# A change to a kernel

A Trainium2 kernel in raw Bass. Each change is traced through the code before it is run; then its result is given, and at the end why.

## The inputs

From the reference program:

~~~python
D_MODEL = 1024
BATCH = 1
SEQ = 256
DEPTH = 1
CHUNK = 64
POOL_GROUPS = 4
POOL_WINDOWS = (2, 4, 8, 16)
POOL_WIDTH = D_MODEL // 2
POOL_GROUP_DIM = POOL_WIDTH // POOL_GROUPS
SB_HEAD_DIM = 64
SB_HEADS = D_MODEL // 128
SB_WIDTH = SB_HEADS * SB_HEAD_DIM
SB_BLOCK = 128
MEM_LEN = 256
X_HEADS = 4
X_HEAD_DIM = D_MODEL // 16
X_WIDTH = X_HEADS * X_HEAD_DIM
N_BRANCHES = 3
D_FF = -(-8 * D_MODEL // (3 * 256)) * 256
RMS_EPS = 1e-6
IN_WIDTH = POOL_WIDTH + 3 * SB_WIDTH + X_WIDTH + N_BRANCHES * D_MODEL
HEAD_DIM = 64
MOBA_HEADS = 8
MOBA_BLOCK = 256
MOBA_TOPK = 3
DSA_HEADS = 8
DSA_MAX_TOPK = 256
IDX_HEADS = 8
IDX_DIM = 64
N_GROUPS = 4
EXPERTS_PER_GROUP = 8
N_EXPERTS = N_GROUPS * EXPERTS_PER_GROUP
EXPERT_TOPK = 2
EXPERT_FF = 512
DISPATCH_BLOCK = 256
Q_CHUNK = 128
ROPE_THETA = 10000.0
NEG = -1e30
MOBA_WIDTH = MOBA_HEADS * HEAD_DIM
DSA_WIDTH = DSA_HEADS * HEAD_DIM
IDX_SCALE = (IDX_HEADS * IDX_DIM) ** -0.5
IN_COLS = sum(IN_SIZES)
def setup_inputs(seed=0):
    out = dict(first_inputs(seed))
    for name, value in second_inputs(seed + 1).items():
        if name != "x":
            out[name + "_2"] = value
    return out
def setup_inputs(seed=0):
    import zlib
    import numpy as np
    out = dict(_drawn_inputs(seed))
    spreads = {}
    factors = {'pool_scale': 2.792,
     'norm_mem': 6.942,
     'norm_ffn_post': 3.063,
     'g_mix_2': 4.26,
     'g_ffn_2': 4.033,
     'b_group_2': 8.0,
     'b_expert_2': 16.01,
     'g_final_2': 8.093}
    for name, (base, spread) in spreads.items():
        noise = np.random.default_rng([zlib.crc32(name.encode()), seed]).standard_normal(out[name].shape)
        drawn = base * np.exp(spread * noise) if base else spread * noise
        out[name] = __import__('jax').numpy.asarray(drawn.astype(out[name].dtype))
    for name, factor in factors.items():
        out[name] = (out[name] * factor).astype(out[name].dtype)
    return out
~~~

## The kernel

This version passes the check below. Parts that the changes do not touch are left out, as marked.

~~~python
import numpy as np
import concourse.bass as bass
from concourse import mybir
F32 = mybir.dt.float32
F32R = mybir.dt.float32r
I32 = mybir.dt.int32
ACT = mybir.ActivationFunctionType
ALU = mybir.AluOpType
AX = mybir.AxisListType
P = 128
T = 256
TB = T // P
D = 1024
KC = D // P
# ... lines 15 to 19 left out
UC = 256
# ... lines 21 to 25 left out
GROUPS, PER_GROUP = 4, 8
EXPERTS = GROUPS * PER_GROUP
EFF = 512
SLOTS = 32
QUAD = 4
WINDOWS = (2, 4, 8, 16)
CAUSAL = P + T
TABLE = {}
# ... lines 34 to 77 left out
def unit_plan(a):
    units = []
    def add(name, w, c0, kc=KC, cols=UC, k0=0, **more):
# ... lines 81 to 210 left out
def layers_kernel(nc, a, table, windows, out):
# ... lines 212 to 234 left out
    o_at = at
# ... lines 236 to 239 left out
    gain_rows = [put(f"gain_row{i}", [P, D], F32) for i in range(2)]
# ... lines 241 to 243 left out
    ones = put("ones", [P, P], F32)
    stat = put("stat", [P, 8, 8], F32)
    sq_part = put("sq_part", [P, TB, 4], F32)
# ... lines 247 to 254 left out
    def const(name):
        lo, hi = TABLE[name]
        return tab[:, lo:hi]
    ident = const("ident")
    temp_at = arena_at + 4 * SLOT_B
    temp_end = arena_at + 12 * SLOT_B
    where = temp_at
# ... lines 262 to 291 left out
    where = heads_end
# ... lines 293 to 299 left out
    assert where == arena_at + 10 * SLOT_B
# ... lines 301 to 303 left out
    n3 = nc.alloc_sbuf_tensor_at("n3", [P, TB, D], F32, offset=o_at)
    assert TABLE["sin"][1] - TABLE["later"][0] == TB * D
    n3g = nc.alloc_sbuf_tensor_at("n3g", [P, TB, KC, P], F32, offset=tab_at + 4 * TABLE["later"][0])
    n3T = nc.alloc_sbuf_tensor_at("n3T", [P, KC, T], F32, offset=o_at + 8192)
    mo = split_at + 4 * SLOT_B
    def moe(name, shape, dt=F32, where=None):
        nonlocal mo
        size = -(-4 * int(np.prod(shape[1:])) // 32) * 32
        if where is None:
            where = mo
            mo += size
        assert mo <= split_end, name
        return nc.alloc_sbuf_tensor_at(name, shape, dt, offset=where)
    assert o_end - o_at >= 16384 + 4096
    y_quad = moe("y_quad", [P, D], where=o_at + 16384)
    logits = moe("logits", [P, TB, 36])
    exp_in = moe("exp_in", [P, TB, 36])
    exp_out = moe("exp_out", [P, TB, 36])
    masked_e = moe("masked_e", [P, TB, EXPERTS + 6])
    left_e = moe("left_e", [P, TB, EXPERTS + 6])
    top2 = moe("top2", [P, TB, 8])
    pick_g = moe("pick_g", [P, TB, GROUPS])
    r_s = moe("r_s", [P, 16, TB])
    chosen = moe("chosen", [P, TB, EXPERTS])
    gate_e = moe("gate_e", [P, TB, EXPERTS])
    rank = moe("rank", [P, TB, EXPERTS])
# ... lines 330 to 336 stand in the diff
    hid_T = moe("hid_T", [P, P])
    ps = nc.alloc_psum_tensor("ps", [P, 8, 512], F32)
    bank_of, bank_before = {}, {}
    turn, last_in = 0, {}
    for u, x in enumerate(units):
        if x["form"] == "F":
            continue
        bank = {"g": 0, "u": 1}.get(x["name"], turn % 2)
# ... lines 345 to 353 left out
    def sem(name):
        return nc.alloc_semaphore(name)
    landed = [sem(f"unit_landed{i}") for i in range(3)]
    hi_ready, lo_ready = sem("w_hi_ready"), sem("w_lo_ready")
    unit_done = sem("unit_done")
    out_act, out_dve = sem("unit_out_act"), sem("unit_out_dve")
    in_mem, in_rows, in_ident, in_table, in_win, in_mix = (
        sem(f"in_{n}") for n in ("mem", "rows", "ident", "table", "windows", "mix"))
    in_x = [sem("in_x0"), sem("in_x1")]
    in_gain = [sem("in_gain0"), sem("in_gain1")]
    h_ready, sq_ready, y_half, sq_half = sem("h_ready"), sem("sq_part_ready"), sem("ffn_y_half"), sem("ffn_sq_half")
    row_done, f_ready, xh_ready, x_ready = sem("rstd_row_done"), sem("x_f_ready"), sem("x_hi_ready"), sem("x_ready")
    half_ready, sig_ready = sem("minus_half_ready"), sem("gate_sigmoid")
    row_kept, gate2_scaled = sem("row_kept"), sem("gate2_scaled")
    gate_out, up_out = sem("ffn_gate_out"), sem("ffn_up_out")
    sum_ready, sum_hi, n3_ready = sem("merge_sum_ready"), sem("merge_hi"), sem("n3_ready")
    hg_ready, route_T, route_out = sem("hg_ready"), sem("route_T"), sem("route_out")
    vec_T = sem("vec_T")
    sq_done, mean_done, root_done, norm_T = (sem(n) for n in ("sq_done", "mean_done", "rstd_done", "norm_T"))
    pool_w, pool_mixed, pool_p, pool_out = (sem(n) for n in ("pool_w", "pool_mixed", "pool_p", "pool_out"))
    z_done, prep_done, exp_done, mid_ready, mid_done, expo_ready, a_done, right_ready, o_done, pair_out = (
        sem(n) for n in ("z_done", "prep_done", "exp_done", "mid_ready", "mid_done", "expo_ready", "a_done",
                         "right_ready", "o_done", "pair_out"))
    merged_ready = sem("merged_ready")
    act_hi, act_ready = sem("ffn_act_hi"), sem("ffn_act_ready")
    rot_done, rope_done, wi_T = sem("rot_done"), sem("rope_done"), sem("wi_out")
    ix_z, ix_relu, ix_acc = sem("index_z"), sem("index_relu"), sem("index_acc")
    act_chain, dve_chain = sem("act_chain"), sem("dve_chain")
    ones_ready = sem("ones_ready")
    in_route, count_done = sem("in_route"), sem("count_done")
    logit_done, route_sel, rank_done, passes_ready = (sem(n) for n in ("logit_done", "route_sel", "rank_done",
                                                                       "passes_ready"))
    landed_w = [[sem(f"{parity}_w{n}") for n in (1, 3, 2)] for parity in ("even", "odd")]
    first_half = [sem(f"first_half_w{n}") for n in (1, 3, 2)]
    in_third3 = [sem(f"third_w{n}_in") for n in (1, 3, 2)]
    route_in, route_exp = sem("route_in"), sem("route_exp")
    xg_part, hot_part, slot_moved = sem("xg_part"), sem("hot_part"), sem("slot_moved")
# ... lines 391 to 400 stand in the diff
        return sum((x["name"] in BY_VECTOR) == vector for x in units[:u + 1] if x["form"] != "F")
    def wait_out(eng, u):
        if units[u]["name"] in BY_VECTOR:
            eng.wait_ge(out_dve, outs(u, True))
        else:
            eng.wait_ge(out_act, outs(u, False))
    def kind(k):
        return "sb" if k < 8 else "x" if k < 12 else "moba" if k < 20 else "dsa"
# ... lines 409 to 422 left out
    norm_event, post_event, moe_event, last_event = (0, 1, 3, 5), (2, 4), 6, 7
# ... lines 424 to 433 left out
    def _(sp):
        def load(u):
            if u >= 3:
                sp.wait_ge(lo_ready, u - 2)
            kc, cols = units[u]["kc"], units[u]["cols"]
            dst = ring[:, u % 3, 0:kc * cols].rearrange("p (c n) -> p c n", c=kc)
            for c0, c1, src in units[u]["src"]:
                sp.dma_start(dst[:, :, c0:c1], src).then_inc(landed[u % 3], 16)
        for tb in range(TB):
            sp.dma_start(h[:, tb, :], a["x"][0, P * tb:P * tb + P, :]).then_inc(in_x[tb], 16)
        load(0)
        sp.wait_ge(in_rows, 80)
        load(1)
        sp.dma_start(mem_tok[:, :, :], a["mem"][0].rearrange("(b p) n -> p b n", p=P)).then_inc(in_mem, 16)
# ... lines 448 to 451 left out
        with sp.Fori(2, NF - 1) as i:
            addresses = [sp.snap(i * UC), sp.snap(i * UC + FF), sp.snap(i * 2 - 2)]
            freed = [sp.snap(i * 3 + (S2 - 3 + j - 2)) for j in range(3)]
            for j in range(3):
                s = (S2 + j) % 3
                sp.wait_ge(lo_ready, freed[j])
# ... lines 458 to 463 left out
                sp.dma_start(dst, src).then_inc(landed[s], 16)
# ... lines 465 to 467 left out
        def expert_load(e, places, which, landing):
            src = sources[which][:, bass.ds(e, 1), :, :].rearrange("p e c n -> p (e c) n")
            sp.dma_start(places[which], src).then_inc(landing, 16)
        def half_load(which, half):
            n = (KC, KC, 4)[which] // 2
            part = slice(n * half, n * half + n)
            landing = (first_half, landed_w[1])[half][which]
            sp.dma_start(odd_w[which][:, part, :], sources[which][:, 0, part, :]).then_inc(landing, 16)
        for u in range(S2 + 3 * (NF - 2), U):
            if u == second_merge + 2:
                sp.wait_ge(o_done, 20)
# ... lines 479 to 481 left out
            elif u >= out20:
                if u == out20:
                    sp.wait_ge(o_done, 28)
                which, half = divmod(u - out20, 2)
                half_load(1 + which, half)
            load(u)
        sp.wait_ge(merged_ready, 8)
        expert_load(1, even_w, 0, landed_w[0][0])
        sp.wait_ge(lo_ready, U)
        expert_load(1, even_w, 1, landed_w[0][1])
        expert_load(1, even_w, 2, landed_w[0][2])
        sp.wait_ge(unit_done, U)
        for which in range(3):
            expert_load(2, third_w, which, in_third3[which])
        for which in range(3):
            sp.wait_ge((e_w1, e_up, e_y)[which], 1)
            expert_load(3, odd_w, which, landed_w[1][which])
        def stream(pass_, lo_pair):
            with sp.Fori(lo_pair, EXPERTS // 2) as i:
                for odd in range(2):
                    e = sp.snap(i * 2 + odd)
                    used = sp.snap(i * 2 + (pass_ * EXPERTS + odd - 1))
                    for which in range(3):
                        sp.wait_ge((e_w1, e_up, e_y)[which], used)
                        expert_load(e, (even_w, odd_w)[odd], which, landed_w[odd][which])
        stream(0, 2)
        sp.wait_ge(passes_ready, 1)
        n_pass = sp.value_load(passes_i[0:1, 0:1], min_val=1, max_val=T // SLOTS)
        with sp.If(n_pass > 1):
            with sp.Fori(1, n_pass) as again:
# ... lines 512 to 518 stand in the diff
    def _(pool):
        nc.gpsimd.memset(minus_half[:, :], -0.5).then_inc(half_ready, 1)
        pool.wait_ge(half_ready, 1)
        def row_load(i, v):
            pool.dma_start(gain_rows[i][:, :], v.partition_broadcast(P)).then_inc(in_gain[i], 16)
        def inverse_root(n):
            pool.wait_ge(mean_done, n + 1)
            nc.gpsimd.tensor_tensor(stat[:, n, 6:8], stat[:, n, 2:4], minus_half[:, :], ALU.pow)\
                .then_inc(root_done, 1)
        rest = TABLE["ident"][1]
# ... lines 529 to 533 left out
        def add_up(layer):
            g, n, u0 = ((gates, 8, first["merge"]), (gates2, 8, second_merge))[layer]
            for j in range(4):
                for b in (1, 2)[:2 - layer]:
                    u = u0 + (4 + 2 * j + b - 1 if layer == 0 else 4 + j)
                    total = g[:, 2 * j:2 * j + 2, :].rearrange("p a b -> p (a b)")
                    part = g[:, n * b + 2 * j:n * b + 2 * j + 2, :].rearrange("p a b -> p (a b)")
                    pool.wait_ge(out_dve, outs(u, True))
                    done = (2 * j + b if layer == 0 else 8 + j + 1)
                    nc.gpsimd.tensor_tensor(total, total, part, ALU.add).then_inc(sum_ready, 1)
                    pool.wait_ge(sum_ready, done)
        row_load(0, a["norm_mix_post"][0])
        row_load(1, a["norm_ffn_post"][0])
        for c0, n, w, b in ((0, GROUPS, "w_group_2", "b_group_2"), (GROUPS, EXPERTS, "w_expert_2", "b_expert_2")):
# ... lines 548 to 557 left out
        for j in range(8):
# ... lines 559 to 561 left out
            part = gates2[:, 2 * j:2 * j + 2, :]
# ... lines 563 to 568 left out
    def _(pe):
        mm = nc.tensor.matmul
# ... lines 571 to 574 left out
        def unit(u):
            x = units[u]
            kc, cols, s = x["kc"], x["cols"], u % 3
# ... lines 578 to 592 left out
        def dense(x, bank, hi, lo, part_ready=None):
            kc, cols = x["kc"], x["cols"]
# ... lines 595 to 649 left out
        def row(n):
            pe.wait_ge(root_done, norm_event[n] + 1)
            for tb in range(TB):
                scale = stat[:, norm_event[n], 6 + tb:7 + tb].to_broadcast([P, P])
# ... lines 654 to 664 left out
        def norm(n):
# ... lines 666 to 676 left out
            if n == 0:
                pe.wait_ge(in_rows, 80)
                nc.tensor.transpose(ps[:, 7, 0:36], rows[:, :], ident[0:36, 0:36]).then_inc(vec_T, 1)
# ... lines 680 to 741 left out
        for step, *arg in plan:
# ... lines 743 to 805 left out
            elif step == "rope":
# ... lines 807 to 811 left out
                mm(ps[:, 7, 0:n], const("rotate"), prob_b[r % 2][:, 0:n], start=True, stop=True)\
                    .then_inc(rot_done, 1)
            elif step == "index":
                pe.wait_ge(rope_done, 3)
                for i in (arg[0], arg[0] + 1):
# ... lines 817 to 820 left out
                    mm(ps[:, bank, 0:P], q[:, 0:P], kk[:, 0:P], start=True, stop=True)
                    mm(ps[:, bank, P:CAUSAL], q[:, P:T], kk, start=True, stop=True).then_inc(ix_z, 1)
            elif step == "route":
# ... lines 824 to 827 left out
                for tb in range(TB):
                    for c in range(2):
                        last = nc.tensor.transpose(ps[:, 2 + r, T * c + P * tb:T * c + P * tb + P],
                                                   n3[:, tb, UC * r + P * c:UC * r + P * c + P], ident)
                last.then_inc(route_T, 1)
            elif step == "memory":
                if arg[0] == 0:
                    row(1)
            elif step in ("finish", "topk", "select", "sigmoid"):
                pass
# ... lines 838 to 851 stand in the diff
            if not looped:
                pe.wait_ge(n3_ready, 2)
# ... lines 854 to 866 stand in the diff
                if looped:
                    places, landing = (even_w, odd_w)[e % 2], landed_w[e % 2]
                    arrived = pe.snap(q * 32 + 8 * (e + e % 2))
                else:
                    places = (odd_w, even_w, third_w, odd_w)[e]
                    landing = (landed_w[1], landed_w[0], in_third3, landed_w[1])[e]
                    arrived = (16, 16, 16, 32)[e]
                done = pe.snap(e0 + e) if looped else e
                for n in range(2):
                    if not looped and e == 0:
                        pe.wait_ge(first_half[n], 16)
# ... lines 878 to 887 stand in the diff
                pe.wait_ge(e_hidT, done + 1)
                for b in range(4):
                    for g in range(4):
                        last = mm(ps[SLOTS * g:SLOTS * g + SLOTS, 7, 0:UC],
# ... lines 892 to 905 stand in the diff
        with pe.Fori(1, n_pass * (EXPERTS // QUAD)) as q:
            quad_body(q)
    @block.scalar
    def _(act):
        chain = [0]
        fn = nc.scalar.activation
        def link(ins):
            chain[0] += 1
            ins.then_inc(act_chain, 1)
            act.wait_ge(act_chain, chain[0])
        nc.scalar.add_instruction(mybir.InstLoadActFuncSet(act_func_set_id=EXP_AND_LN, ins=[], outs=[],
                                                           name=nc.get_next_instruction_name()))
        act.dma_start(ident, table[:, 0:P]).then_inc(in_ident, 16)
# ... lines 919 to 929 left out
        def split_one(u):
            x = units[u]
            n = x["kc"] * x["cols"]
# ... lines 933 to 935 left out
            fn(w_hi[:, u % 3, 0:n], ring[:, u % 3, 0:n], ACT.Copy).then_inc(hi_ready, 1)
        def split_ffn(i, j):
# ... lines 938 to 943 left out
            fn(w_hi[:, s, :], ring[:, s, :], ACT.Copy).then_inc(hi_ready, 1)
        copies = {"mk": mk, "q": q1, "k": k1, "xq": xq}
        tokens = {"mv": mv, "p": p_tok, "v": v1, "vb": vb, "va": va}
        def evacuate(u):
# ... lines 948 to 951 left out
            if name in copies:
                scale = 0.125 if name in ("q", "xq") else 1.0
                dst = copies[name][:, 2 * j:2 * j + 2, :].rearrange("p a b -> p (a b)")
                fn(dst, full, ACT.Copy, scale=scale).then_inc(out_act, 1)
            elif name in tokens:
# ... lines 957 to 960 left out
                else:
                    for tb in range(TB):
                        ins = fn(dst[:, tb, UC * j:UC * j + UC], full[:, UC * tb:UC * tb + UC], ACT.Copy,
                                 scale=stat[:, norm_event[3], 6 + tb:7 + tb])
                        link(ins) if tb == 0 else ins.then_inc(out_act, 1)
            elif name in ("gate", "gate2"):
                dst = (gates if name == "gate" else gates2)[:, 2 * j:2 * j + 2, :]
                fn(dst.rearrange("p a b -> p (a b)"), full, ACT.Copy).then_inc(out_act, 1)
            elif name == "kiwi":
                act.wait_ge(sq_done, 4)
                link(fn(score_b[0][0:8, 0:T], full[0:8, T:2 * T], ACT.Copy, scale=512.0 ** -0.5))
                fn(prob_b[0][:, 0:T], full[:, 0:T], ACT.Copy).then_inc(out_act, 1)
            elif name in ROPED:
# ... lines 974 to 976 left out
                fn(prob_b[r % 2][:, :], full, ACT.Copy).then_inc(out_act, 1)
            else:
                raise ValueError(name)
        def squares(event, src, ready, junk=junk):
            for tb in range(TB):
                ready(tb)
                ins = fn(junk[:, :], src[:, tb, :], ACT.Square, accum_out=stat[:, event, tb:tb + 1])
                link(ins) if tb == 0 else ins.then_inc(sq_done, 1)
        def norm_hi(n, g):
            act.wait_ge(f_ready, 4 * n + g + 1)
            fn((x_hi, o_hi)[n][:, 2 * g:2 * g + 2, :].rearrange("p a b -> p (a b)"),
               x_f[:, 2 * g:2 * g + 2, :].rearrange("p a b -> p (a b)"), ACT.Copy).then_inc(xh_ready, 1)
        def column_squares(src, j, count, junk=junk):
            for tb in range(TB):
                ins = fn(junk[:, 0:UC], src(tb), ACT.Square, accum_out=sq_part[:, tb, j:j + 1])
                link(ins) if tb == 0 else ins.then_inc(sq_ready, 1)
            act.wait_ge(sq_ready, count)
        def scores(k):
            s = k % 2
            if kind(k) == "sb":
# ... lines 997 to 1001 left out
                fn(score_b[s][:, 0:CAUSAL], score_b[s][:, 0:CAUSAL], ACT.Ln, bias=1.0).then_inc(exp_done, 1)
            else:
                act.wait_ge(prep_done, k - 7)
                scale = 1.0 if kind(k) == "x" else 0.125
                c = (0, T, 2 * T) if kind(k) == "x" else (0, P, CAUSAL)
                src = ps[:, 4 + s, :] if kind(k) == "x" else score_b[s]
                for tb in range(TB):
                    ins = fn(prob_b[s][:, c[tb]:c[tb + 1]], src[:, c[tb]:c[tb + 1]], ACT.Exp,
                             bias=softmax[:, 8 * s + tb:8 * s + tb + 1], scale=scale,
                             accum_out=softmax[:, 8 * s + 2 + tb:8 * s + 3 + tb])
                    link(ins) if tb == 0 else ins.then_inc(exp_done, 1)
        def middle(k):
            if k >= 12:
                act.wait_ge(mid_done, k + 1)
                fn(right_b[k % 2][:, 0:CAUSAL], ps[:, (6, 2)[k % 2], 0:CAUSAL], ACT.Copy).then_inc(right_ready, 1)
            if kind(k) == "sb":
                act.wait_ge(expo_ready, k + 1)
                fn(right_b[k % 2][:, 0:CAUSAL], expo_b[k % 2][:, 0:CAUSAL], ACT.Exp).then_inc(a_done, 1)
        used = 0
        for step, *arg in plan:
            if step == "norm" and arg[0] == 0:
                squares(norm_event[0], h, lambda tb: act.wait_ge(in_x[tb], 16))
# ... lines 1024 to 1033 left out
            elif step == "residual":
                if arg[0] == 1:
                    act.wait_ge(unit_done, G0 + 3 * NF)
                    for tb in range(TB):
                        if tb:
                            act.wait_ge(y_half, 2)
                        for half in range(2):
                            fn(junk[:, 0:512], ps[:, 4 + 2 * tb + half, :], ACT.Square,
                               accum_out=sq_part[:, tb, half:half + 1]).then_inc(sq_half, 1)
                            act.wait_ge(sq_half, 2 * tb + half + 1)
# ... lines 1044 to 1046 left out
                for g in range(4):
                    act.wait_ge(norm_T, 4 * n + g + 1)
                    for c in (2 * g, 2 * g + 1):
                        ins = fn(x_hi[:, c, :], ps[:, 2 + g, T * (c % 2):T * (c % 2) + T], ACT.Copy,
                                 scale=vec[:, gain_at[n] + c:gain_at[n] + c + 1])
                    ins.then_inc(xh_ready, 1)
# ... lines 1053 to 1074 left out
            elif step == "sigmoid":
# ... lines 1076 to 1079 left out
                for b, j in arg[1]:
                    part = g[:, 8 * b + 2 * j:8 * b + 2 * j + 2, :].rearrange("p a b -> p (a b)")
                    fn(part, part, ACT.Sigmoid).then_inc(sig_ready, 1)
            elif step == "finish":
# ... lines 1084 to 1086 left out
                fn(x_hi[:, 2 * j:2 * j + 2, :].rearrange("p a b -> p (a b)"),
                   g[:, 2 * j:2 * j + 2, :].rearrange("p a b -> p (a b)"), ACT.Copy).then_inc(sum_hi, 1)
            elif step == "row":
                pass
            elif step == "pool_window":
                act.wait_ge(pool_w, 1)
                for b in range(2):
                    ins = fn(mixed[:, 2 * b:2 * b + 2, :].rearrange("p a b -> p (a b)"), ps[:, 6 + b, :], ACT.Copy)
                    link(ins) if b == 0 else ins.then_inc(pool_mixed, 1)
# ... lines 1096 to 1100 left out
            elif step == "index":
                for i in (arg[0], arg[0] + 1):
# ... lines 1103 to 1105 left out
                    fn(score_b[i % 2][:, 0:CAUSAL], ps[:, 4 + i % 2, 0:CAUSAL], ACT.Relu).then_inc(ix_relu, 1)
            elif step == "ffn":
                def gate(i):
                    act.wait_ge(gate_out, i + 1)
                    fn(silu_g[:, :], silu_g[:, :], ACT.Silu).then_inc(out_act, 1)
# ... lines 1111 to 1121 left out
                used = G0 + 3 * NF
        act.wait_ge(root_done, moe_event + 1)
        for tb in range(TB):
            fn(n3g[:, tb, :, :], n3[:, tb, :].rearrange("t (p c) -> t c p", c=KC), ACT.Copy,
               scale=stat[:, moe_event, 6 + tb:7 + tb]).then_inc(n3_ready, 1)
        act.wait_ge(route_in, 1)
        fn(exp_out[:, :, :].rearrange("p a b -> p (a b)"), exp_in[:, :, :].rearrange("p a b -> p (a b)"), ACT.Exp)\
            .then_inc(route_exp, 1)
# ... lines 1130 to 1152 stand in the diff
        v = nc.vector
        def link(ins):
            chain[0] += 1
            ins.then_inc(dve_chain, 1)
            dve.wait_ge(dve_chain, chain[0])
        next_split = [0]
        def split(u):
            while next_split[0] <= min(u, U - 1):
                split_one(next_split[0])
                next_split[0] += 1
        def split_one(u):
            n = units[u]["kc"] * units[u]["cols"]
# ... lines 1165 to 1175 left out
        def flat(x):
            return x.rearrange("p a b -> p (a b)")
        def mean_square(event):
            v.tensor_scalar(stat[:, event, 2:4], stat[:, event, 0:2], 1.0 / D, EPS, ALU.mult, ALU.add)\
                .then_inc(mean_done, 1)
        def gather_squares(event, n):
            link(v.tensor_reduce(stat[:, event, 0:2], sq_part[:, :, 0:n], AX.X, ALU.add))
            mean_square(event)
            dve.wait_ge(root_done, event + 1)
        def take_row(n):
            dve.wait_ge(row_done, n + 1)
            ins = v.tensor_copy(rstd_row[:, :], ps[:, 6 if n < 2 else 2, 0:T])
            if n < 3:
                link(ins)
            else:
                ins.then_inc(row_kept, 1)
                dve.wait_ge(row_kept, 1)
        def norm_full(n, g):
            dve.wait_ge(norm_T, 4 * n + g + 1)
            for c in (2 * g, 2 * g + 1):
                gain = vec[:, gain_at[n] + c:gain_at[n] + c + 1]
                ins = v.scalar_tensor_tensor(x_f[:, c, :], ps[:, 2 + g, T * (c % 2):T * (c % 2) + T], gain,
                                             rstd_row[:, :], ALU.mult, ALU.mult)
                link(ins) if c % 2 == 0 else ins.then_inc(f_ready, 1)
        def norm_lo(n, g):
            dve.wait_ge(xh_ready, 4 * n + g + 1)
            part = slice(2 * g, 2 * g + 2)
# ... lines 1203 to 1208 left out
        def post(n):
# ... lines 1210 to 1212 left out
            else:
                dve.wait_ge(unit_done, G0 + 3 * NF)
                dve.wait_ge(in_gain[1], 16)
                for i, tb in enumerate((1, 0)):
                    if i:
                        dve.wait_ge(sq_half, 2)
                    for half in range(2):
                        v.tensor_tensor(y_tok[:, tb, 512 * half:512 * half + 512], ps[:, 4 + 2 * tb + half, :],
                                        gain_rows[1][:, 512 * half:512 * half + 512], ALU.mult).then_inc(y_half, 1)
# ... lines 1222 to 1224 left out
            def low(g):
                dve.wait_ge(xh_ready, 4 * (n + 2) + g + 1)
                for c in (2 * g, 2 * g + 1):
                    at_c = gain_at[n + 2] + c
                    ins = v.scalar_tensor_tensor(x_lo[:, c, :], ps[:, 2 + g, T * (c % 2):T * (c % 2) + T],
                                                 vec[:, at_c:at_c + 1], x_hi[:, c, :].bitcast(F32), ALU.mult,
                                                 ALU.subtract)
                ins.then_inc(x_ready, 1)
            for g in range(6):
                if g < 4:
                    cols = slice(UC * g, UC * g + UC)
                    for tb in range(TB):
                        v.scalar_tensor_tensor(h[:, tb, cols], y_tok[:, tb, cols],
                                               stat[:, post_event[n], 6 + tb:7 + tb], h[:, tb, cols], ALU.mult,
                                               ALU.add).then_inc(h_ready, 1)
                if g >= 2:
                    low(g - 2)
            dve.wait_ge(sq_done, n + 3)
            mean_square(norm_event[n + 2])
        columns = ((0, P), (P, CAUSAL))
        def maxima(k):
            kd, z, s = kind(k), ps[:, 4 + k % 2, :], k % 2
            dve.wait_ge(z_done, k + 1)
            if kd != "sb":
# ... lines 1249 to 1251 left out
                else:
                    hide = const("hide") if kd == "moba" else score[:, :]
                    for tb, (c0, c1) in enumerate(columns):
                        link(v.tensor_tensor_reduce(out=score_b[s][:, c0:c1], in0=z[:, c0:c1],
                                                    in1=hide[:, c0:c1], scale=1.0, scalar=-3e38, op0=ALU.add,
                                                    op1=ALU.max,
                                                    accum_out=softmax[:, 8 * s + 4 + tb:8 * s + 5 + tb]))
                v.tensor_scalar(softmax[:, 8 * s:8 * s + 2], softmax[:, 8 * s + 4:8 * s + 6],
                                -1.0 if kd == "x" else -0.125, None, ALU.mult).then_inc(prep_done, 1)
# ... lines 1261 to 1275 left out
        def weights(k):
            kd, z, s = kind(k), ps[:, 4 + k % 2, :], k % 2
            dve.wait_ge(exp_done, k + 1)
            if kd == "sb":
# ... lines 1280 to 1282 left out
                v.tensor_tensor(soft, soft, const("keep"), ALU.mult).then_inc(mid_ready, 1)
            else:
                cut = (0, T, 2 * T) if kd == "x" else (0, P, CAUSAL)
                link(v.reciprocal(softmax[:, 8 * s + 6:8 * s + 8], softmax[:, 8 * s + 2:8 * s + 4]))
                for tb in range(TB):
                    part = prob_b[s][:, cut[tb]:cut[tb + 1]]
                    ins = v.tensor_scalar(part, part, softmax[:, 8 * s + 6 + tb:8 * s + 7 + tb], None, ALU.mult)
                    link(ins) if tb == 0 else ins.then_inc(mid_ready, 1)
        def keep_past(k):
            if kind(k) == "sb":
                dve.wait_ge(a_done, k + 1)
                right = right_b[k % 2][:, 0:CAUSAL]
                v.tensor_tensor(right, right, const("keep"), ALU.mult).then_inc(right_ready, 1)
        def merge(u):
# ... lines 1297 to 1300 left out
            part = flat(g[:, n * b + 2 * j:n * b + 2 * j + 2, :])
            v.tensor_tensor(part, part, ps[:, bank_of[u], :], ALU.mult).then_inc(out_dve, 1)
        def finish(j, layer):
            count = 4 * layer + j + 1
            dve.wait_ge(sum_hi, count)
            v.tensor_tensor(flat(x_lo[:, 2 * j:2 * j + 2, :]), flat((gates, gates2)[layer][:, 2 * j:2 * j + 2, :]),
                            flat(x_hi[:, 2 * j:2 * j + 2, :]).bitcast(F32), ALU.subtract).then_inc(merged_ready, 1)
        roped = {"qi": qi, "kb": kb, "qb": qb, "ka": ka, "qa": qa}
        def rope(r, u):
# ... lines 1310 to 1316 left out
            v.tensor_tensor(dst, expo_b[s][:, 0:n], right_b[s][:, 0:n], ALU.add).then_inc(rope_done, 1)
        def ffn():
            def gate(i, done):
                dve.wait_ge(unit_done, done)
                if not (isinstance(i, int) and i == 0):
                    dve.wait_ge(act_hi, i)
                v.tensor_tensor(halves(silu_g[:, :]), halves(ps[:, 0, :]), row_twice, ALU.mult).then_inc(gate_out, 1)
# ... lines 1324 to 1354 left out
        v.memset(ones[:, :], 1.0).then_inc(ones_ready, 1)
        dve.wait_ge(ones_ready, 1)
        used = 0
        for step, *arg in plan:
            if step == "norm" and arg[0] == 0:
                dve.wait_ge(sq_done, 1)
# ... lines 1361 to 1372 left out
            elif step == "memory":
                g = arg[0]
                if g < 0:
                    dve.wait_ge(sq_done, 2)
# ... lines 1377 to 1398 left out
            elif step == "unit":
# ... lines 1400 to 1418 left out
                elif units[u]["name"] == "out2":
                    j = units[u]["j"]
                    dve.wait_ge(unit_done, u + 1)
                    part = h[:, :, UC * j:UC * j + UC]
# ... lines 1423 to 1428 left out
                    v.tensor_tensor(n3[:, :, UC * j:UC * j + UC], part, gain, ALU.mult).then_inc(hg_ready, 1)
            elif step == "pool_mix":
                dve.wait_ge(pool_p, 1)
                for g in range(4):
# ... lines 1433 to 1435 left out
                    ins = v.scalar_tensor_tensor(o_lo[:, g, :], src, gain, o_hi[:, g, :].bitcast(F32), ALU.mult,
                                                 ALU.subtract)
                    link(ins) if g < 3 else ins.then_inc(pool_out, 1)
# ... lines 1439 to 1454 left out
            elif step == "route":
                r = arg[0]
                dve.wait_ge(route_T, r + 1)
                v.tensor_copy(flat(n3T[:, 2 * r:2 * r + 2, :]), ps[:, 2 + r, :]).then_inc(route_out, 1)
            elif step == "rope":
                rope(*arg)
            elif step == "index":
                for i in (arg[0], arg[0] + 1):
                    dve.wait_ge(ix_relu, i + 1)
                    for tb, (c0, c1) in enumerate(columns):
                        w, src = index_w[:, tb, i:i + 1], score_b[i % 2][:, c0:c1]
                        if i == 0:
                            ins = v.tensor_scalar(score[:, c0:c1], src, w, None, ALU.mult)
                        else:
                            ins = v.scalar_tensor_tensor(score[:, c0:c1], src, w, score[:, c0:c1], ALU.mult, ALU.add)
                        link(ins) if tb == 0 else ins.then_inc(ix_acc, 1)
# ... lines 1471 to 1477 left out
            elif step == "select":
                link(v.tensor_scalar(score[:, :], work[:, :], TAKEN / 2, NEG, ALU.is_gt, ALU.mult))
                link(v.tensor_tensor(score[:, :], score[:, :], const("hide"), ALU.add))
        dve.wait_ge(hg_ready, 4)
        v.memset(masked_e[:, :, EXPERTS:], PAD)
        v.memset(top2[:, :, :], PAD)
        link(v.tensor_scalar(slot_no[:, :], const("slot"), 1.0, None, ALU.add))
# ... lines 1485 to 1488 left out
        for tb in range(TB):
            link(v.scalar_tensor_tensor(logits[:, tb, :], ps[:, 6 + tb, 0:36], stat[:, moe_event, 6 + tb:7 + tb],
                                        b_route[:, :], ALU.mult, ALU.add))
# ... lines 1492 to 1495 left out
        gmax, place, gsum, _, _, total, share = (r_s[:, i, :] for i in range(7))
        lg, le = logits[:, :, 0:GROUPS], logits[:, :, GROUPS:36]
        link(v.tensor_reduce(gmax, lg, AX.X, ALU.max))
        tt(pick_g[:, :, :], lg, wide(gmax, GROUPS), ALU.is_equal)
        tt(pick_g[:, :, :], pick_g[:, :, :], const("revg").unsqueeze(1).to_broadcast([P, TB, GROUPS]), ALU.mult)
        link(v.tensor_reduce(place, pick_g[:, :, :], AX.X, ALU.max))
        tt(pick_g[:, :, :], pick_g[:, :, :], wide(place, GROUPS), ALU.is_equal)
        link(v.tensor_scalar(pick_g[:, :, :], pick_g[:, :, :], 1.0, -NEG, ALU.subtract, ALU.mult))
        own = pick_g[:, :, :].unsqueeze(3).to_broadcast([P, TB, GROUPS, PER_GROUP])
        real = masked_e[:, :, 0:EXPERTS]
        tt(real.rearrange("p b (g e) -> p b g e", g=GROUPS), le.rearrange("p b (g e) -> p b g e", g=GROUPS), own,
           ALU.add)
        for tb in range(TB):
            link(v.max(best8[:, tb, :], masked_e[:, tb, 0:EXPERTS]))
        link(v.tensor_copy(top2[:, :, 0:2], best8[:, :, 0:2]))
        for tb in range(TB):
            link(v.match_replace(left_e[:, tb, :], top2[:, tb, :], masked_e[:, tb, :], TAKEN))
        v.tensor_scalar(chosen[:, :, :], left_e[:, :, 0:EXPERTS], TAKEN / 2 + PAD / 2, None, ALU.is_lt)\
            .then_inc(route_sel, 1)
        dve.wait_ge(route_sel, 1)
        tt(exp_in[:, :, 0:GROUPS], lg, wide(gmax, GROUPS), ALU.subtract)
# ... lines 1517 to 1523 stand in the diff
            link(v.tensor_reduce(gsum, exp_out[:, :, 0:GROUPS], AX.X, ALU.add))
            link(v.reciprocal(gsum, gsum))
            link(v.tensor_reduce(total, exp_out[:, :, GROUPS:36], AX.X, ALU.add))
            link(v.reciprocal(total, total))
            tt(gate_e[:, :, :], exp_out[:, :, GROUPS:36], wide(total, EXPERTS), ALU.mult)
            tt(gate_e[:, :, :], gate_e[:, :, :], chosen[:, :, :], ALU.mult)
            link(v.tensor_reduce(share, gate_e[:, :, :], AX.X, ALU.add))
            link(v.reciprocal(share, share))
            tt(share, share, gsum, ALU.mult)
# ... lines 1533 to 1539 stand in the diff
            dve.wait_ge(passes_ready, 1)
        def quad_body(q, i, again=None):
            looped = not isinstance(q, int)
            e0 = dve.snap(q * QUAD) if looped else 0
            at_e = dve.snap(i * QUAD) if looped else i * QUAD
            slots = slot_no[:, :].unsqueeze(1).to_broadcast([P, QUAD, SLOTS])
            if again is not None:
                dve.wait_ge(slot_moved, again)
            for tb in range(TB):
                mine = rank[:, tb, bass.ds(at_e, QUAD)].unsqueeze(2).to_broadcast([P, QUAD, SLOTS])
                hot = one_hot[:, tb, :].rearrange("p (e s) -> p e s", e=QUAD)
                v.tensor_tensor(hot, slots, mine, ALU.is_equal).then_inc(hot_part, 1)
                dve.wait_ge(hot_part, q * 2 + (tb + 1))
            if not looped:
                gate_weights()
            for tb in range(TB):
                hot = one_hot[:, tb, :].rearrange("p (e s) -> p e s", e=QUAD)
                gate = gate_e[:, tb, bass.ds(at_e, QUAD)].unsqueeze(2).to_broadcast([P, QUAD, SLOTS])
                ins = v.tensor_tensor(gated_hot[:, tb, :].rearrange("p (e s) -> p e s", e=QUAD), hot, gate, ALU.mult)
            ins.then_inc(hot_ready, 1)
# ... lines 1560 to 1586 stand in the diff
        n_pass = dve.value_load(passes_i[0:1, 0:1], min_val=1, max_val=T // SLOTS)
        with dve.If(n_pass > 1):
            with dve.Fori(1, n_pass) as again:
                v.tensor_scalar(slot_no[:, :], slot_no[:, :], float(SLOTS), None, ALU.add).then_inc(slot_moved, 1)
                with dve.Fori(0, EXPERTS // QUAD) as i:
# ... lines 1592 to 1605 stand in the diff
        "w_in_2", "w_proj_a_2", "w_proj_b_2", "w_out_2", "g_ffn_2", "w_group_2", "b_group_2", "w_expert_2",
        "b_expert_2", "w1_2", "w3_2", "w2_2", "g_final_2"]
def kernel(**inputs):
    import concourse.bacc as bacc
    from concourse.bass_utils import run_bass_kernel_spmd
    nc = bacc.Bacc("TRN2", target_bir_lowering=False, num_devices=1)
    arrays, aps = {}, {}
    for name in _INS:
# ... lines 1614 to 1623 left out
~~~

## The check

Each version is built for the chip and then run in the instruction-level simulator with its race detector on. The run must end, and the outputs must be finite and agree with the reference within bounds. A version can fail by a data race, a semaphore race, a deadlock, NaN or inf, wrong values, a read of memory that it has not written, or a refusal by the build. The simulator fills memory that was never written with NaN and refuses most reads of bytes that still belong to an earlier tile.

## Change 1, to the kernel above

~~~diff
--- before.py
+++ after.py
@@ -330,7 +330,8 @@
     slot_no = moe("slot_no", [P, SLOTS])
     one_hot = moe("one_hot", [P, TB, P])
     gated_hot = moe("gated_hot", [P, TB, P])
-    gate_T = moe("gate_T", [P, T])
+    gate_T = moe("gate_T", [P, QUAD, T], where=o_at + 16384)
+    y_part = moe("y_part", [P, 2, UC])
     xg = moe("xg", [P, KC, P])
     silu_e = moe("silu_e", [P, P])
     hid = moe("hid", [P, P])
@@ -391,10 +392,13 @@
     hot_ready, xg_done, xg_ready, gt_done, gt_ready = (sem(n) for n in ("hot_ready", "xg_done", "xg_ready",
                                                                         "gt_done", "gt_ready"))
     e_w1 = sem("e_w1")
-    e_up, e_silu, e_hid, e_hidT, e_y, e_yA, e_yD = (sem(n) for n in (
-        "e_up", "e_silu", "e_hid", "e_hidT", "e_y", "e_y_act", "e_y_dve"))
-    comb_done, comb_added = sem("comb_done"), [sem("comb_added0"), sem("comb_added1")]
-    fin_ready, fin_out = sem("final_ready"), sem("final_out")
+    e_up, e_silu, e_hid, e_hidT, e_y, e_yA = (sem(n) for n in (
+        "e_up", "e_silu", "e_hid", "e_hidT", "e_y", "e_y_act"))
+    gt_rest = sem("gt_rest")
+    sq_low, gain_high, sq_all = sem("final_sq_low"), sem("final_gain_high"), sem("final_sq_all")
+    comb_done = sem("comb_done")
+    fin_gain, fin_out = sem("final_gain"), sem("final_out")
+    fin_ready = [sem("final_ready0"), sem("final_ready1")]
     def landings(u):
         return 16 * sum(len(units[v]["src"]) for v in range(u % 3, u + 1, 3))
     def outs(u, vector):
@@ -512,7 +516,7 @@
                 stream(again, 0)
             sp.nop()
         for tb in range(TB):
-            sp.wait_ge(fin_ready, tb + 1)
+            sp.wait_ge(fin_ready[tb], 1)
             sp.dma_start(out[0, P * tb:P * tb + P, :], n3[:, tb, :]).then_inc(fin_out, 16)
         sp.wait_ge(fin_out, 32)
     @block.gpsimd
@@ -838,14 +842,17 @@
             else:
                 raise ValueError(step)
         route_logits(3)
-        for _ in range(16):
-            mm(ps[:, 2, 0:P], ones[:, :], ident, start=True, stop=True)
+        for g in range(4):
+            mm(ps[:, g, :].rearrange("p (a b) -> p a b", a=TB), ident, h[:, :, UC * g:UC * g + UC], start=True,
+               stop=True)
+        for _ in range(8):
+            mm(ps[:, 7, P:2 * P], ones[:, :], ident, start=True, stop=True)
         pe.wait_ge(route_sel, 1)
-        mm(ps[:, 1, 0:2 * EXPERTS], const("before"), chosen[:, :, :].rearrange("p b e -> p (b e)"), start=True,
+        mm(ps[:, 4, 0:2 * EXPERTS], const("before"), chosen[:, :, :].rearrange("p b e -> p (b e)"), start=True,
            stop=False)
-        mm(ps[:, 1, EXPERTS:2 * EXPERTS], ones[:, :], chosen[:, 0, :], start=False, stop=True).then_inc(rank_done, 1)
-        mm(ps[:, 5, 0:EXPERTS], ones[:, :], chosen[:, 0, :], start=True, stop=False)
-        mm(ps[:, 5, 0:EXPERTS], ones[:, :], chosen[:, 1, :], start=False, stop=True).then_inc(count_done, 1)
+        mm(ps[:, 4, EXPERTS:2 * EXPERTS], ones[:, :], chosen[:, 0, :], start=False, stop=True).then_inc(rank_done, 1)
+        mm(ps[:, 6, 0:EXPERTS], ones[:, :], chosen[:, 0, :], start=True, stop=False)
+        mm(ps[:, 6, 0:EXPERTS], ones[:, :], chosen[:, 1, :], start=False, stop=True).then_inc(count_done, 1)
         def quad_body(q):
             looped = not isinstance(q, int)
             e0 = pe.snap(q * QUAD) if looped else 0
@@ -854,13 +861,30 @@
             pe.wait_ge(hot_part, q * 2 + 2)
             for c in range(KC):
                 for tb in range(TB):
-                    last = mm(ps[:, 2 + c // 4, P * (c % 4):P * (c % 4) + P], n3g[:, tb, c, :],
+                    last = mm(ps[:, 4 + c // 4, P * (c % 4):P * (c % 4) + P], n3g[:, tb, c, :],
                               one_hot[:, tb, :], start=tb == 0, stop=tb == 1)
             last.then_inc(xg_done, 1)
-            pe.wait_ge(hot_ready, q + 1)
-            for tb in range(TB):
-                last = nc.tensor.transpose(ps[:, 0, P * tb:P * tb + P], gated_hot[:, tb, :], ident)
-            last.then_inc(gt_done, 1)
+            def spread_gates():
+                pe.wait_ge(hot_ready, q + 1)
+                for e in range(QUAD):
+                    for tb in range(TB):
+                        at_e = T * (e % 2) + P * tb
+                        for g in range(4):
+                            last = mm(ps[SLOTS * g:SLOTS * g + SLOTS, 4 + e // 2, at_e:at_e + P],
+                                      gated_hot[:, tb, SLOTS * e:SLOTS * e + SLOTS], ident, start=True, stop=True,
+                                      tile_position=(0, SLOTS * g))
+                last.then_inc(gt_done, 1)
+            def add_to_tokens(e):
+                if e == 0:
+                    pe.wait_ge(gt_ready, q + 1)
+                    pe.wait_ge(gt_rest, q + 1)
+                pe.wait_ge(e_yA, pe.snap(e0 + (e + 1)) if looped else e + 1)
+                for tb in range(TB):
+                    for g in range(4):
+                        part = slice(SLOTS * g, SLOTS * g + SLOTS)
+                        last = mm(ps[:, g, T * tb:T * tb + T], gate_T[part, e, P * tb:P * tb + P], y_part[part, e % 2, :],
+                                  start=False, stop=True, tile_position=(SLOTS * g, 0), skip_group_check=True)
+                last.then_inc(comb_done, 1)
             pe.wait_ge(xg_part, q + 1)
             pe.wait_ge(xg_ready, q + 1)
             for e in range(QUAD):
@@ -878,10 +902,14 @@
                     pe.wait_ge(landing[n], arrived)
                     for c in range(KC):
                         for g in range(4):
-                            last = mm(ps[SLOTS * g:SLOTS * g + SLOTS, 4 + e % 2, P * n:P * n + P],
+                            last = mm(ps[SLOTS * g:SLOTS * g + SLOTS, 6, P * n:P * n + P],
                                       xg[:, c, SLOTS * e:SLOTS * e + SLOTS], places[n][:, c, P * g:P * g + P],
                                       start=c == 0, stop=c == KC - 1, tile_position=(0, SLOTS * g))
                     last.then_inc((e_w1, e_up)[n], 1)
+                if e == 0:
+                    spread_gates()
+                else:
+                    add_to_tokens(e - 1)
                 if not looped and e == 0:
                     pe.wait_ge(first_half[2], 16)
                 pe.wait_ge(landing[2], arrived)
@@ -892,14 +920,7 @@
                                   hid_T[:, SLOTS * b:SLOTS * b + SLOTS], places[2][:, b, UC * g:UC * g + UC],
                                   start=b == 0, stop=b == 3, tile_position=(0, SLOTS * g))
                 last.then_inc(e_y, 1)
-            pe.wait_ge(gt_ready, q + 1)
-            pe.wait_ge(e_yA, e0 * 2 + 2 * QUAD)
-            pe.wait_ge(e_yD, e0 * 2 + 2 * QUAD)
-            for tb in range(TB):
-                for half in range(2):
-                    last = mm(ps[:, 2 * tb + half, :], gate_T[:, P * tb:P * tb + P],
-                              y_quad[:, 512 * half:512 * half + 512], start=True, stop=True)
-                last.then_inc(comb_done, 1)
+            add_to_tokens(QUAD - 1)
         quad_body(0)
         pe.wait_ge(passes_ready, 1)
         n_pass = pe.value_load(passes_i[0:1, 0:1], min_val=1, max_val=T // SLOTS)
@@ -1130,23 +1151,31 @@
         def quad_body(q):
             e0 = act.snap(q * QUAD) if not isinstance(q, int) else 0
             act.wait_ge(xg_done, q + 1)
-            fn(xg[:, 0:4, :].rearrange("p a b -> p (a b)"), ps[:, 2, :], ACT.Copy).then_inc(xg_part, 1)
-            act.wait_ge(gt_done, q + 1)
-            fn(gate_T[:, :], ps[:, 0, 0:T], ACT.Copy).then_inc(gt_ready, 1)
+            fn(xg[:, 0:4, :].rearrange("p a b -> p (a b)"), ps[:, 4, :], ACT.Copy).then_inc(xg_part, 1)
             for e in range(QUAD):
                 act.wait_ge(e_up, e0 + (e + 1))
-                fn(silu_e[:, :], ps[:, 4 + e % 2, 0:P], ACT.Silu).then_inc(e_silu, 1)
+                fn(silu_e[:, :], ps[:, 6, 0:P], ACT.Silu).then_inc(e_silu, 1)
+                if e == 0:
+                    act.wait_ge(gt_done, q + 1)
+                    fn(gate_T[:, 0:2, :].rearrange("p a b -> p (a b)"), ps[:, 4, :], ACT.Copy).then_inc(gt_ready, 1)
                 act.wait_ge(e_y, e0 + (e + 1))
-                for g in (0, 1):
-                    fn(y_quad[SLOTS * e:SLOTS * e + SLOTS, UC * g:UC * g + UC],
-                       ps[SLOTS * g:SLOTS * g + SLOTS, 7, 0:UC], ACT.Copy).then_inc(e_yA, 1)
+                fn(y_part[:, e % 2, :], ps[:, 7, 0:UC], ACT.Copy).then_inc(e_yA, 1)
         quad_body(0)
         act.wait_ge(passes_ready, 1)
         n_pass = act.value_load(passes_i[0:1, 0:1], min_val=1, max_val=T // SLOTS)
         with act.Fori(1, n_pass * (EXPERTS // QUAD)) as q:
             quad_body(q)
-        act.wait_ge(comb_done, n_pass * (EXPERTS // QUAD * TB))
-        squares(last_event, h, lambda tb: act.wait_ge(comb_added[tb], n_pass * (EXPERTS // QUAD)), y_quad)
+        act.wait_ge(comb_done, n_pass * EXPERTS)
+        for i in range(2):
+            if i:
+                act.wait_ge(gain_high, 1)
+            for tb in range(TB):
+                ins = fn(y_quad[:, 0:512].rearrange("p (a b) -> p a b", a=2), ps[:, 2 * i:2 * i + 2, T * tb:T * tb + T],
+                         ACT.Square, accum_out=sq_part[:, tb, i:i + 1])
+                link(ins) if tb == 0 else ins.then_inc((sq_low, sq_all)[i], 1)
+        act.wait_ge(root_done, last_event + 1)
+        act.wait_ge(fin_gain, 1)
+        fn(n3[:, 0, :], n3[:, 0, :], ACT.Copy, scale=stat[:, last_event, 6:7]).then_inc(fin_ready[0], 1)
     @block.vector
     def _(dve):
         chain = [0]
@@ -1517,7 +1546,7 @@
         v.tensor_tensor(exp_in[:, :, GROUPS:36], real, wide(best8[:, :, 0], EXPERTS), ALU.subtract)\
             .then_inc(route_in, 1)
         dve.wait_ge(rank_done, 1)
-        link(v.scalar_tensor_tensor(flat(rank[:, :, :]), ps[:, 1, 0:2 * EXPERTS], 1.0, flat(chosen[:, :, :]), ALU.add,
+        link(v.scalar_tensor_tensor(flat(rank[:, :, :]), ps[:, 4, 0:2 * EXPERTS], 1.0, flat(chosen[:, :, :]), ALU.add,
                                     ALU.mult))
         def gate_weights():
             dve.wait_ge(route_exp, 1)
@@ -1533,7 +1562,7 @@
             tt(gate_e[:, :, :], gate_e[:, :, :], wide(share, EXPERTS), ALU.mult)
         def count_passes():
             dve.wait_ge(count_done, 1)
-            link(v.tensor_reduce(r_s[:, 8, 0:1], ps[:, 5, 0:EXPERTS], AX.X, ALU.max))
+            link(v.tensor_reduce(r_s[:, 8, 0:1], ps[:, 6, 0:EXPERTS], AX.X, ALU.max))
             link(v.tensor_scalar(exp_in[:, 0, 0:8], const("steps"), r_s[:, 8, 0:1], None, ALU.is_lt))
             link(v.tensor_reduce(r_s[:, 8, 1:2], exp_in[:, 0, 0:8], AX.X, ALU.add))
             v.tensor_copy(passes_i[:, :], r_s[:, 8, 1:2]).then_inc(passes_ready, 1)
@@ -1560,27 +1589,19 @@
             if not looped:
                 count_passes()
             dve.wait_ge(xg_done, q + 1)
-            v.tensor_copy(flat(xg[:, 4:8, :]), ps[:, 3, :]).then_inc(xg_ready, 1)
+            v.tensor_copy(flat(xg[:, 4:8, :]), ps[:, 5, :]).then_inc(xg_ready, 1)
             for e in range(QUAD):
                 done = dve.snap(e0 + (e + 1)) if looped else e + 1
                 dve.wait_ge(e_silu, done)
                 v.tensor_tensor(hid[:, :].rearrange("p (b i) -> p i b", b=4),
                                 silu_e[:, :].rearrange("p (i b) -> p i b", b=4),
-                                ps[:, 4 + e % 2, P:2 * P].rearrange("p (i b) -> p i b", b=4), ALU.mult)\
+                                ps[:, 6, P:2 * P].rearrange("p (i b) -> p i b", b=4), ALU.mult)\
                     .then_inc(e_hid, 1)
                 dve.wait_ge(e_hid, done)
                 v.transpose(hid_T[:, :], hid[:, :]).then_inc(e_hidT, 1)
-                dve.wait_ge(e_y, done)
-                for g in (2, 3):
-                    v.tensor_copy(y_quad[SLOTS * e:SLOTS * e + SLOTS, UC * g:UC * g + UC],
-                                  ps[SLOTS * g:SLOTS * g + SLOTS, 7, 0:UC]).then_inc(e_yD, 1)
-            for tb in range(TB):
-                dve.wait_ge(comb_done, q * 2 + (tb + 1))
-                for half in range(2):
-                    part = h[:, tb, 512 * half:512 * half + 512]
-                    ins = v.tensor_tensor(part, part, ps[:, 2 * tb + half, :], ALU.add)
-                ins.then_inc(comb_added[tb], 1)
-                dve.wait_ge(comb_added[tb], q + 1)
+                if e == 0:
+                    dve.wait_ge(gt_done, q + 1)
+                    v.tensor_copy(flat(gate_T[:, 2:4, :]), ps[:, 5, :]).then_inc(gt_rest, 1)
         quad_body(0, 0)
         with dve.Fori(1, EXPERTS // QUAD) as i:
             quad_body(i, i)
@@ -1592,14 +1613,22 @@
                     quad_body(dve.snap(again * (EXPERTS // QUAD) + i), i, again)
             dve.nop()
         dve.wait_ge(in_gain[1], 32)
-        for tb in range(TB):
-            link(v.tensor_tensor(n3[:, tb, :], h[:, tb, :], gain_rows[1][:, :], ALU.mult))
-        dve.wait_ge(sq_done, 5)
+        dve.wait_ge(comb_done, n_pass * EXPERTS)
+        for i in (1, 0):
+            if i == 0:
+                dve.wait_ge(sq_low, 1)
+            cols = slice(512 * i, 512 * i + 512)
+            for tb in range(TB):
+                ins = v.tensor_tensor(n3[:, tb, cols].rearrange("p (a b) -> p a b", a=2),
+                                      ps[:, 2 * i:2 * i + 2, T * tb:T * tb + T],
+                                      gain_rows[1][:, cols].rearrange("p (a b) -> p a b", a=2), ALU.mult)
+            ins.then_inc((fin_gain, gain_high)[i], 1)
+        dve.wait_ge(sq_all, 1)
+        dve.wait_ge(fin_gain, 1)
+        link(v.tensor_reduce(stat[:, last_event, 0:2], sq_part[:, :, 0:2], AX.X, ALU.add))
         mean_square(last_event)
         dve.wait_ge(root_done, last_event + 1)
-        for tb in range(TB):
-            v.tensor_scalar(n3[:, tb, :], n3[:, tb, :], stat[:, last_event, 6 + tb:7 + tb], None, ALU.mult)\
-                .then_inc(fin_ready, 1)
+        v.tensor_scalar(n3[:, 1, :], n3[:, 1, :], stat[:, last_event, 7:8], None, ALU.mult).then_inc(fin_ready[1], 1)
     block_cm.__exit__(None, None, None)
 _INS = ["x", "mem", "norm_mix_pre", "w_in", "w_pool_mix", "pool_scale", "w_pool_o", "w_sb_o", "norm_mem", "w_mem_kv",
         "w_x_o", "w_out", "norm_mix_post", "norm_ffn_pre", "w_ffn_in", "w_ffn_out", "norm_ffn_post", "g_mix_2",
~~~

### Trace

1. Hunks in diff order.
   - Buffers: `gate_T` becomes [P, 4, 256] at `o_at + 16384`, on top of `y_quad`. `y_part` [P, 2, 256] is new.
   - Semaphores: `e_yD` and `comb_added` go. `gt_rest`, `sq_low`, `gain_high`, `sq_all`, `fin_gain` and two `fin_ready` come.
   - SP: output waits on `fin_ready[tb]`.
   - PE prologue: `h` goes into banks 0 to 3, eight fillers go into bank 7 columns 128:256, rank goes to bank 4 and count to bank 6.
   - PE quad: xg in banks 4/5, `spread_gates`, `add_to_tokens`, w1/w3 in bank 6, y in bank 7.
   - ACT: reads banks 4, 6 and 7, writes `gate_T[0:2]` and `y_part`, then squares banks 0 to 3 into `y_quad` and scales token block 0.
   - DVE: rank from 4, count from 6, xg from 5, `gate_T[2:4]`, then final gain from PSUM and scaling of block 1.

2. Space. `gate_T` is 4*256*4 = 4096 bytes, exactly what `assert o_end - o_at >= 16384 + 4096` covers. `n3T` ends at o_at + 16384. The printed `moe` sizes add up to 12352 bytes with `y_part`, 1024 more than before. The split region's size is in left-out lines; growth is small.

3. Does the running sum in banks 0 to 3 keep its bits? The four `ident` matmuls use `start=True`, output all 128 partitions and 512 columns, and set the bits. Later `start=True` writes go to 7 (fillers), 4 and 6 (rank, count), 4/5 (xg, gates), 6 and 7. None touches 0 to 3, so `start=False` in `add_to_tokens` adds. Banks 2 and 3 earlier held route transposes; the wait on `route_out` would sit in `route_logits`, which is left out. Nothing printed contradicts it.

4. Gate layout. For e=3, tb=1, g=2 the output is partitions 64:96, bank 5, columns 256+128 to 512. The copy of bank 5 into `gate_T[:, 2:4, :]` puts it at e=3, tokens 128:256. y for column block g lies on partitions 32g, and `y_part[part, e % 2, :]` matches `gate_T[part, e, ...]`. K=32, M=128, N=256 in row tile g always goes to bank g, so different row tiles use different banks, as the Trainium skill's PSUM page demands. Values agree.

5. Bank reuse in quad 0. PE waits `xg_part` and `xg_ready` before `spread_gates` rewrites 4/5. `add_to_tokens(0)` waits `gt_ready` and `gt_rest` before the next quad's xg. Bank 6: y(e) waits `e_hidT`, after silu and hid have read it, so w1(e+1) is clear. Count in bank 6 is read by DVE before `xg_ready`, which PE awaits. Bank 7: y(1) follows `add_to_tokens(0)`, which waits `e_yA >= 1`; the next quad's y(0) follows `e_yA >= 4`.

6. SBUF reuse. `y_part[0]` is rewritten at e=2 after `e_y >= 3`, which follows add(0) in PE order; matmuls complete in order. `gated_hot` is rewritten in quad 1 after DVE's `gt_done >= 1`. `gate_T` is rewritten after `gt_done >= 2`, which follows add(3). `one_hot` is rewritten after expert 3's silu, hence after xg. These close.

7. Counts. `e_yA` rises once per expert: middle quad q=4, e=1 waits 16+1+1 = 18 inside `add_to_tokens(1)`. The last of one pass waits 32. `comb_done` reaches 32 per pass, matching `n_pass * EXPERTS`. No cycle: ACT's silu(0) precedes its `gt_done` wait, PE issues `spread_gates` before `e_hidT`, and DVE waits `gt_done` after `e_hidT`. SP's waits on `e_w1`, `e_up` and `e_y` still match.

8. Fillers: who uses bank 7 then? DVE reads the logits as `ps[:, 6 + tb, 0:36]`, so bank 7 for tb=1. PE goes from `route_logits(3)` through the four `h` matmuls into `mm(ps[:, 7, P:2 * P], ...)`, and only afterwards meets `pe.wait_ge(route_sel, 1)`. No printed wait orders the fillers after DVE's read. Bytes are disjoint (0:36 against 128:256), yet bank and quadrants are the same. The PSUM page says to guard by bank × quadrant, because a different address in the same bank still collides. The removed fillers used bank 2, which DVE was not reading for logits. The only separation is elapsed time: four fp32 matmuls of 512 columns probably give DVE time to finish. This is a possible bank conflict, certain only if the detector judges by ordering rather than by simultaneous access.

9. Final squares on ACT. Each writes `y_quad[:, 0:512]`:
   - i=0, tb=0: `link`, so its completion is awaited.
   - i=0, tb=1: `.then_inc(sq_low, 1)`, no ACT wait.
   - i=1, tb=0: follows `act.wait_ge(gain_high, 1)` and writes the same bytes.
   
   Does `gain_high` imply `sq_low`? DVE's order is `for i in (1, 0)`; at i=1 it waits for nothing but `in_gain[1]` and `comb_done`, then increments `gain_high`. It waits `sq_low` only at i=0. So the two ACT writes of `y_quad` have no semaphore between them, only queue order.

10. Does that matter? Elsewhere ACT awaits each scratch write: `squares` links tb=0 although the accumulators differ, and the residual loop does `act.wait_ge(sq_half, 2 * tb + half + 1)` after every `junk` write. Their common bytes are the scratch. The programming rules ask for same-engine waits because of deep pipelines. The data is discarded, so values survive; the overlapping writes are still unordered for a race detector.

11. PSUM in the tail. ACT reads banks 0/1 while DVE reads 2/3; `sq_low` and `gain_high` guard the swap. `sq_all` covers the accumulators for `tensor_reduce`. `root_done` and `fin_gain` cover ACT's scaling of `n3[:, 0, :]`, the i=1 half having completed earlier on DVE. `fin_ready[1]` comes after DVE's own wait on `root_done`. `y_quad` over `gate_T` is safe after `comb_done`. Operands are legal: one PSUM input per DVE instruction, fp32 throughout.

12. Weighing. Arithmetic, bits, counts and space hold as far as printed. Two orderings stay open: bank 7 fillers against the logits read, met first, and the repeated unawaited write of `y_quad`, present on every schedule. Both are data races and neither would damage values in the usual timing. The forecast is a race report, with doubt over how strictly the detector treats disjoint bytes in one bank and in-order writes by one engine.

Verdict before the run: it fails with a data race (chance of passing: 36 in 100).

### Result

The version failed with a data race.

~~~text
PsumBankConflict: PSUM bank conflict (core 0): DVE READ(ps) and the earlier PE WRITE(ps) both use PSUM bank 7, partitions 0-31, and nothing orders them: the earlier instruction is PE instruction #4766 and engine DVE is only synchronized with PE instructions through #4756.
Prior Instruction I-4871 :  PE Matmult out=[dt.float32@ps_set+3712:[[4096, 128], [1, 128]]] in=[dt.float32@tab_59_set:[[2380, 128], [1, 128]], dt.float32@ones_61_set:[[128, 128], [1, 128]]] start_tensor_calc=True stop_tensor_calc=True tile_size=(128, 128) tile_position=(0, 0) 
Current Instruction I-7739 : DVE TensorScalarPtr wait:S[dve_chain]>=199 out=[dt.float32@logits_116_set+36:[[72, 128], [1, 36]]] in=[dt.float32@ps_set+3584:[[4096, 128], [1, 36]], dt.float32@stat_62_set+55:[[64, 128], [1, 1]], dt.float32@b_route_66_set:[[36, 128], [1, 36]]] op0=AluOpType.mult reverse0=False op1=AluOpType.add reverse1=False apply_transpose=False is_tensor_scalar_addr=False is_scalar_tensor_tensor=True is_tensor_tensor_scan=False negate_second_output=False  update:S[dve_chain]++1
~~~

## Trying a fix

Step 8 found it: PE filler #4766 writes bank 7 from byte 3712 while DVE's block-1 logits read starts at 3584, synchronized only through #4756. Bank 5 is idle then. The unawaited `y_quad` rewrite of step 9 gets its wait on `sq_low` too.

~~~diff
--- before.py
+++ after.py
@@ -847,5 +847,5 @@
                stop=True)
         for _ in range(8):
-            mm(ps[:, 7, P:2 * P], ones[:, :], ident, start=True, stop=True)
+            mm(ps[:, 5, P:2 * P], ones[:, :], ident, start=True, stop=True)
         pe.wait_ge(route_sel, 1)
         mm(ps[:, 4, 0:2 * EXPERTS], const("before"), chosen[:, :, :].rearrange("p b e -> p (b e)"), start=True,
@@ -1169,4 +1169,5 @@
         for i in range(2):
             if i:
+                act.wait_ge(sq_low, 1)
                 act.wait_ge(gain_high, 1)
             for tb in range(TB):
~~~

Bank 5 last held the transposes of route 3, whose copy `route_logits(3)` likely awaits, and its next reader waits for `xg_done`. The fillers thus miss both logits banks and the sums in banks 0 to 3. The `sq_low` wait adds no cycle, since ACT raises that count itself earlier. No count or space total changes. The remaining risk is a later fault that the first stop hid, in the row-tiled sums or the tail. Chance of passing: 80 in 100.

The patched version passed the check.

The run confirms that the fillers in bank 5 meet no reported conflict; the patched version was not run on a chip. This cures the fault and keeps the eight fillers. "byte 3712" is wrong: 3712 and 3584 count fp32 elements. "Bank 5 is idle then" rests on the left-out lines of `route_logits`. The `sq_low` wait orders ACT's scratch writes; no run tested it alone.

## Why change 1 failed

The deciding rule is in the Trainium skill's PSUM page: engines are kept apart by bank and quadrant, not by address. Before the change the fillers wrote bank 2, which the logits read does not use.

A chip would be at risk too: the page reports `PSUM_COLLISION` and mostly wrong reads when the accesses overlap, disjoint columns included. Whether the four `h` matmuls always leave DVE enough time was not run.

The trace in hindsight. The forecast was right. Step 8 decided it; the result settles its doubt, since the checker judges by ordering even with disjoint bytes. Step 10 is false in "Elsewhere ACT awaits each scratch write": in `squares` only tb=0 is linked, and tb=1 merely does `ins.then_inc(sq_done, 1)`. The second suspect (steps 9 and 10), the unawaited rewrite of `y_quad`, is gone from the patched version, where ACT waits for `sq_low` first. Whether the checker would have reported it was not run. The 12352 bytes of step 2, the 18 of step 7 and its 32 recount correctly. Step 2's limit and step 3's wait on `route_out` rested on left-out lines.

To carry over. When a PE write, a filler matmul included, moves to another PSUM bank, list every ACT or DVE access to the same quadrants of that bank that may still be open at that point in PE order. Require that each of them is ordered against the write, before or after it, for instance by semaphore waits, direct or through another engine, even where the columns are disjoint.
